# A change to a kernel

A Trainium2 kernel in raw Bass. Each change is traced through the code before it is run; then its result is given, and at the end why.

## The inputs

From the reference program:

~~~python
D_MODEL = 1024
BATCH = 1
SEQ = 256
DEPTH = 2
DEC_BATCH = 8
DEC_SEQ = 4
PAST_LEN = 2048
PAGE_SIZE = 128
A_WIDTH = D_MODEL
A_GROUPS = 8
A_GROUP_DIM = A_WIDTH // A_GROUPS
A_CHUNK = 128
R_HEADS = 4
R_QK_DIM = D_MODEL // R_HEADS
R_V_DIM = 2 * R_QK_DIM
R_QK_WIDTH = R_HEADS * R_QK_DIM
R_V_WIDTH = R_HEADS * R_V_DIM
R_CHUNK = 128
ROPE_BASE = 10000.0
IN_COLS = 2 * A_WIDTH + 2 * R_QK_WIDTH + 2 * R_V_WIDTH + 2 * D_MODEL
N_GROUPS = 4
EXPERTS_PER_GROUP = 8
N_EXPERTS = N_GROUPS * EXPERTS_PER_GROUP
TOP_K = 2
EXPERT_DIM = 256
EPS = 1e-6
kernel_name = "hybrid_gmlp_retention_hmoe_decode_step"
_drawn_inputs = setup_inputs
def setup_inputs(seed: int = 0) -> dict:
    key = jax.random.key(seed)
    ks = jax.random.split(key, 24)
    nrm = jax.random.normal
    D = D_MODEL
    f32 = jnp.float32
    return {
        "x_prompt": nrm(ks[0], (BATCH, SEQ, D), f32),
        "x_sample": nrm(ks[1], (DEC_BATCH, DEC_SEQ, D), f32),
        "state_ret": 0.05 * nrm(ks[2], (DEPTH, DEC_BATCH, R_HEADS, R_QK_DIM, R_V_DIM), f32),
        "c_prompt": nrm(ks[3], (BATCH, D), f32),
        "c_sample": nrm(ks[4], (DEC_BATCH, D), f32),
        "w_mod": 0.5 * D ** -0.5 * nrm(ks[5], (DEPTH, D, 6 * D), f32),
        "b_mod": 0.02 * nrm(ks[6], (DEPTH, 6 * D), f32),
        "norm1_g": 1.0 + 0.02 * nrm(ks[7], (DEPTH, D), f32),
        "w_in": D ** -0.5 * nrm(ks[8], (DEPTH, D, IN_COLS), f32),
        "ln_v_g": 1.0 + 0.02 * nrm(ks[9], (DEPTH, A_WIDTH), f32),
        "ln_v_b": 0.02 * nrm(ks[10], (DEPTH, A_WIDTH), f32),
        "w_s": A_CHUNK ** -0.5 * nrm(ks[11], (DEPTH, A_GROUPS, A_CHUNK, A_CHUNK), f32),
        "b_s": 1.0 + 0.02 * nrm(ks[12], (DEPTH, A_GROUPS, A_CHUNK), f32),
        "w_a_out": A_WIDTH ** -0.5 * nrm(ks[13], (DEPTH, A_WIDTH, D), f32),
        "w_b_out": R_V_WIDTH ** -0.5 * nrm(ks[14], (DEPTH, R_V_WIDTH, D), f32),
        "w_o": D ** -0.5 * nrm(ks[15], (DEPTH, D, D), f32),
        "norm2_g": 1.0 + 0.02 * nrm(ks[16], (DEPTH, D), f32),
        "w_router_group": D ** -0.5 * nrm(ks[17], (DEPTH, D, N_GROUPS), f32),
        "b_router_group": 0.01 * nrm(ks[18], (DEPTH, N_GROUPS), f32),
        "w_router_expert": D ** -0.5 * nrm(ks[19], (DEPTH, D, N_EXPERTS), f32),
        "b_router_expert": 0.01 * nrm(ks[20], (DEPTH, N_EXPERTS), f32),
        "w_gate": D ** -0.5 * nrm(ks[21], (DEPTH, N_EXPERTS, D, EXPERT_DIM), f32),
        "w_up": D ** -0.5 * nrm(ks[22], (DEPTH, N_EXPERTS, D, EXPERT_DIM), f32),
        "w_down": EXPERT_DIM ** -0.5 * nrm(ks[23], (DEPTH, N_EXPERTS, EXPERT_DIM, D), f32),
        "final_g": 1.0 + 0.02 * nrm(jax.random.fold_in(key, 99), (D,), f32),
    }
def setup_inputs(seed=0):
    import zlib
    import numpy as np
    out = dict(_drawn_inputs(seed))
    spreads = {}
    factors = {'ln_v_g': 2.761,
     'ln_v_b': 2.86,
     'b_s': 7.474,
     'norm2_g': 3.329,
     'b_router_group': 8.0,
     'b_router_expert': 6.963,
     'final_g': 2.856}
    for name, (base, spread) in spreads.items():
        noise = np.random.default_rng([zlib.crc32(name.encode()), seed]).standard_normal(out[name].shape)
        drawn = base * np.exp(spread * noise) if base else spread * noise
        out[name] = __import__('jax').numpy.asarray(drawn.astype(out[name].dtype))
    for name, factor in factors.items():
        out[name] = (out[name] * factor).astype(out[name].dtype)
    return out
~~~

## The kernel

This version passes the check below. Parts that the changes do not touch are left out, as marked.

~~~python
import math
from contextlib import ExitStack
import numpy as np
import concourse.bass as bass
from concourse import mybir
D = 1024
SEQ = 256
DEPTH = 2
NB, NT = 8, 4
NS = NB * NT
TOK = SEQ + NS
PAST = 2048
P = 128
KT = D // P
HEADS, DK, DV = 4, 256, 512
QKW, VW = HEADS * DK, HEADS * DV
GROUPS, PER_GROUP, FE = 4, 8, 256
NE = GROUPS * PER_GROUP
ROWS = 1 + NB
EPS = 1e-6
SLOT = 4096
RING = 4
CAP = 64
OCAP = 128
PACK = 2 * TOK
HGW = PACK + OCAP
SORTED = -(-PACK // P)
PAIRS = NE // 2
NOVER = (2 * TOK) // (CAP + 1)
MODS = 12
SLOT_STEPS = (
    [("mod", i) for i in range(MODS)] + [(kind, i) for kind in ("v", "u", "ga", "a", "q", "k") for i in range(2)]
    + [("vr", i) for i in range(4)] + [("gr", i) for i in range(4)] + [("st", i) for i in range(NB)]
    + [("gb", 0), ("gb", 1)] + [("b", i) for i in range(4)] + [("o", 0), ("o", 1)]
)
SLOT_OF = {s: n for n, s in enumerate(SLOT_STEPS)}
TOKEN_SLOTS = len(SLOT_STEPS)
MOE_SLOTS = NE // 2 * 3
LAYER_SLOTS = TOKEN_SLOTS + MOE_SLOTS
AHEAD = 6
LATE_FINAL = [(1, 2, 3), (1, 2, 3)]
def layer_steps(l):
    early = (
        [("mod", (0, 0)), ("mod", (0, 2)), ("fold", "first"), ("scale", "low"), ("affine", "low")]
        + [("va", "p0"), ("mod", (0, 1)), ("va", "p1"), ("mod", (0, 3)), ("va", "s"), ("fold", "start"), ("scale", "high"), ("affine", "high")]
    ) if l == 0 else [("affine", 1)]
    begin = [("rstd", 1)] + early
    gmlp = (
        [("v", 0), ("v", 1), ("u", 0), ("lnfold", 0), ("u", 1), ("lnfold", 1), ("mix", 0), ("mix", 1), ("ga", 0)]
# ... lines 50 to 56 stand in the diff
        spread += [step] + late[n:n + 1]
        if n == min(len(late), len(columns) - 1):
            spread += [("fold", "token"), ("scale", 2)]
    retention = (
        [("kts", 0), ("scs", 0), ("kt", 0), ("sc", 0)]
        + [("gr", 0), ("st", 0), ("gr", 1), ("st", 1), ("gr", 2), ("st", 2), ("gr", 3), ("st", 3)]
        + [("r1", 0), ("gb", 0), ("st", 4), ("y", 0), ("f", 0), ("fout", 0), ("kt", 1), ("sc", 1), ("st", 5), ("r1", 1), ("y", 1)]
        + [("kt", 2), ("sc", 2), ("st", 6), ("r1", 2), ("y", 2), ("kt", 3), ("sc", 3), ("st", 7), ("r1", 3), ("y", 3)] + ([] if 3 in LATE_FINAL[l] else [("f", 3), ("fout", 3)])
        + [("ysum", 0), ("gb", 1), ("bts", 0)] + [("bt", i) for i in range(8)]
        + [("gc", 1)] + [("b", i) for i in range(4)]
    )
    ahead = [("mod", (1, i)) for i in range(4)] if l == 0 else [("mod", (1, 10)), ("mod", (1, 11))]
# ... lines 69 to 75 stand in the diff
    return begin + gmlp + spread + retention + route
STEPS = [layer_steps(l) for l in range(DEPTH)]
LAST_MODS = [[("mod", (1, i)) for i in range(4, AHEAD)], []]
GROUPS_OF_MODS = {
# ... lines 80 to 88 stand in the diff
YBANK = 7
RIDE = P + NS
SEVEN_KINDS = ("u", "ga", "a", "q", "k", "vr", "gr")
SEVEN_TILES = ["m1", "m3", "c11", "m5", "m6", "m7", "m4"]
def seven(step):
    kind, i = step
    return kind in SEVEN_KINDS or kind == "b" or step == ("v", 1)
SEVEN_AT = {s: n for n, s in enumerate((l, s) for l in range(DEPTH) for s in STEPS[l] if seven(s))}
BENT_AT = {s: n for n, s in enumerate((l, s) for l in range(DEPTH) for s in STEPS[l] if seven(s) and s[0] in ("v", "u", "ga", "gr"))}
def tiles_of(step, l):
    kind, i = step
    if seven(step):
        return (["s"] if kind in ("v", "vr", "gr") else []) + SEVEN_TILES
    if kind in ("v", "vr", "gr"):
        return ["p0", "p1", "s"]
    if step == ("gb", 1):
        return ["c0", "c1"]
    if kind == "gc":
        return ["c2", "c3"]
    if kind in ("gb", "o"):
        return ["c0", "c1", "c2", "c3"]
    if kind == "mod":
        return ["modp"]
    if kind == "st":
        return [f"{dt}{h}" for dt in range(2) for h in range(HEADS)]
    if kind == "r1":
        return ["y0"]
    if kind == "y":
        return ["y1"]
    if kind == "f":
        return ["f0", "f1"]
    if kind == "htok":
        return ["lgt"] + [f"h{j}" for j in range(6)]
    if kind == "place":
        return ["pos", "cnt"]
    if kind == "gather":
        return [f"s{t}{half}" for t in range(SORTED) for half in range(2)]
    if kind in ("va", "ysum", "offsets", "ssq", "scale", "affine", "fold", "rstd", "busy", "fout"):
        return []
    if kind == "logits":
        return ["lg"]
    if kind == "ob":
        return ["ob"]
    return ["t"]
TILES, used = {}, [0] * 8
def use(key, b):
    TILES[key] = (b, used[b])
    used[b] += 1
turn, waiting = 0, None
def use_fold(b=None):
    global turn, waiting
    if waiting is not None:
        use((*waiting, "modt"), turn % 7 if b is None else b)
        turn += b is None
    waiting = None
for _l in range(DEPTH):
    if _l == 0:
        use((0, "ss1"), YBANK)
    for _s in STEPS[_l]:
        if _s[0] == "ssq":
            use((_l, "ss2"), YBANK)
        if _s == ("st", 0):
            use((_l, "ysample"), YBANK)
        for _t in tiles_of(_s, _l):
            if _t == "c11":
                use((_l, _s, _t), TILES[_l, _s, "m1"][0])
                continue
            use((_l, _s, _t), turn % 7)
            turn += 1
        if _s[0] == "mod" or _s[0] == "fold" and waiting is not None and FOLD_OF[waiting[1][1]][0:2] == (_l, _s[1]):
            use_fold(YBANK if _s in (("fold", "next"), ("fold", "gate")) else None)
        if _s[0] == "mod":
            waiting = (_l, _s)
    for _p in range(PAIRS):
        late = [("bc0", 2), ("bc1", 1), ("bc2", 3)] if _p == 0 else []
        for _t, _b in [("gu", _p % 2)] + late + [("t", 2), ("y0", 3), ("y1", 4)]:
            use((_l, ("pair", _p), _t), _b)
        if _p == PAIRS - 1:
            for _n, _s in enumerate(LAST_MODS[_l]):
                use((_l, _s, "modp"), _n)
# ... lines 169 to 174 left out
for _l in range(DEPTH):
    for _s in STEPS[_l]:
        kind, i = _s
        if kind == "mod":
# ... lines 179 to 183 left out
        elif _s in SLOT_OF and (_l, _s) not in LOADS:
# ... lines 185 to 198 left out
MOD_TURN = {m: n for n, m in enumerate(key[1][1] for key in LOADS if key[1][0] == "mod")}
# ... lines 200 to 205 left out
def row_of(key):
    l, step = key
    if step[0] == "mod":
        m, i = step[1]
        return m * LAYER_SLOTS + SLOT_OF["mod", i]
# ... lines 211 to 215 left out
for _name, _width in [
# ... lines 217 to 219 left out
    ("zeta", HEADS), ("zeta0", HEADS), ("zetas", NB), ("iota", PACK), ("iota4", 4), ("iota8", 8), ("iota32", NE),
# ... lines 221 to 239 left out
def constants():
# ... lines 241 to 274 left out
    put("iota", np.broadcast_to(np.arange(PACK), (P, PACK)))
# ... lines 276 to 301 left out
def build(nc, stream, consts, params, x_in, c_in, gfin, y_out, state_out, state_sample_out, v_out):
    f32, i32 = mybir.dt.float32, mybir.dt.int32
    ALU, ACT, AX = mybir.AluOpType, mybir.ActivationFunctionType, mybir.AxisListType
    with ExitStack() as ctx:
# ... lines 306 to 321 left out
        work = sb("work", [P, WORK])
# ... lines 323 to 339 left out
        sorted_rows = [nc.dram_tensor(f"sorted_rows{l}", (PACK, D), f32).ap() for l in range(DEPTH)]
# ... lines 341 to 396 left out
        place = [0]
        def X(*shape):
            at = place[0]
            place[0] += int(np.prod(shape))
# ... lines 401 to 404 left out
        place[0] = KT * P + SLOT
        square = {1: W(place[0], KT, TOK), 2: W(SG_AT, KT, TOK)}
        hg = X(KT, HGW)
        ot1, ot2 = W(place[0], NOVER, NE), W(place[0] + NOVER * NE, NOVER, NE)
        pick12, above = W(place[0] + 2 * TOK, 2, 3, NE), W(place[0] + 2 * TOK + NOVER * NE, 3, NE)
# ... lines 410 to 418 left out
        xs.append(W(place[0], KT, P))
# ... lines 420 to 426 left out
        assert place[0] <= WORK
# ... lines 428 to 502 left out
        def wait_made(eng, key):
            b, u = TILES[key]
            eng.wait_ge(acc_ready[b], u + 1)
            return ps[b]
# ... lines 507 to 545 left out
        def _(sp):
# ... lines 547 to 563 left out
            for n in range(RING, len(LOADS)):
# ... lines 565 to 571 left out
                if LOADS[n][1] == ("pair", 0, 2):
                    layer = LOADS[n][0]
                    sp.wait_ge(sorted_stored, (layer + 1) * 16 * 6)
                    for t in range(SORTED):
                        rows = min(P, PACK - t * P)
# ... lines 577 to 596 left out
        def _(pool):
# ... lines 598 to 608 left out
            for l in range(DEPTH):
# ... lines 610 to 620 left out
                for step in STEPS[l]:
# ... lines 622 to 654 left out
                    elif kind == "place":
# ... lines 656 to 668 left out
                with pool.If(number > 0):
                    pool.wait_ge(sorted_stored, (l + 1) * 16 * 6)
                    wait_made(pool, (l, ("gather", 0), f"s{SORTED - 1}1"))
# ... lines 672 to 686 left out
        def _(pe):
# ... lines 688 to 817 left out
            for l in range(DEPTH):
                for step in STEPS[l]:
                    kind, i = step
                    if kind == "mod":
                        if l == 0 and step == ("mod", (0, 0)):
# ... lines 823 to 988 left out
                    elif kind == "busy":
# ... lines 990 to 992 left out
                    elif kind == "place":
# ... lines 994 to 1006 left out
                    elif kind == "ob":
                        pe.wait_ge(counts_ready, l * 3 + 2)
                        out = wait_free(pe, (l, step, "ob"))
                        mm(out[:, 0:NE], nn[0:NE, :], C("tri")[0:NE, 0:NE], True, True)
                        mm(out[:, NE:2 * NE], nbb[0:NE, :], C("tri")[0:NE, 0:NE], True, True)
                        made(mm(out[:, 2 * NE:3 * NE], nbb[0:NE, :], C("tri_incl")[0:NE, 0:NE], True, True), (l, step, "ob"))
                    elif kind == "gather":
                        for t in range(SORTED):
                            rows = min(P, PACK - t * P)
# ... lines 1016 to 1023 left out
                for p in range(PAIRS):
# ... lines 1025 to 1037 left out
                    if p == 0:
# ... lines 1039 to 1045 left out
                        with pe.If(number > 0):
                            wait_reads(pe, tiles(l, ("gather", 0), tiles_of(("gather", 0), l)) + tiles(l, pair, ["bc0", "bc1", "bc2"]))
# ... lines 1048 to 1107 left out
        def _(act):
# ... lines 1109 to 1114 left out
            def store_final(l, h):
                wait_reads(act, tiles(l, ("f", h), ("f0", "f1")))
# ... lines 1117 to 1151 left out
            def windows(l, p):
                if p == 0:
                    act.wait_ge(offsets_ready, l + 1)
                    wait_reads(act, tiles(l, ("gather", 0), [f"s{t}{half}" for t in range(3) for half in range(2)]))
                if p == 1:
                    wait_reads(act, tiles(l, ("gather", 0), [f"s{t}{half}" for t in range(3, SORTED) for half in range(2)]))
                    act.wait_ge(tables_ready, l + 1)
                at = [act.value_load(offi[0:1, 2 * p + q:2 * p + q + 1], min_val=0, max_val=PACK) for q in range(2)]
                for q in range(2):
                    last = apply(xs_of(p)[:, :, CAP * q:CAP * q + CAP], hg[:, :, bass.ds(at[q], CAP)], ACT.Copy)
# ... lines 1162 to 1166 left out
            for l in range(DEPTH):
                n_var = 3
                for step in STEPS[l]:
                    kind, i = step
                    if kind == "mod":
# ... lines 1172 to 1206 left out
                        for name in tiles_of(step, l):
                            out = wait_made(act, (l, step, name))
                            taken(apply(sgb[:, 4 * i + int(name[1]), :], out[:, 0:TOK], ACT.Sigmoid), (l, step, name))
                    elif kind in ("a", "q", "k", "b"):
                        first_partial(l, step)
                    elif kind == "vr":
                        if i == 0:
                            act.wait_ge(v_stored, l * 16 + 16)
                        out = wait_made(act, (l, step, "s"))
                        taken(apply(vrs[:, i * P:i * P + P], out[:, 0:P], ACT.Copy), (l, step, "s"))
                        first_partial(l, step)
                        wait_made(act, (l, step, "c11"))
                        taken(apply(parts_of(step)[0], out_of(l, step, "c11"), ACT.Copy), (l, step, "c11"))
                    elif kind == "gr":
                        out = wait_made(act, (l, step, "s"))
                        taken(apply(sgs[:, i * P:i * P + P], out[:, 0:P], ACT.Silu), (l, step, "s"))
                        first_partial(l, step)
                        bend(l, step, parts_of(step), ACT.Silu)
                    elif kind == "st" and i >= 1:
                        store_state(l, i - 1)
                    elif kind == "kts":
                        out = wait_made(act, (l, step, "t"))
                        taken(apply(kzs[:, :], out[:, 0:DK], ACT.Copy), (l, step, "t"))
                    elif kind == "kt":
                        out = wait_made(act, (l, step, "t"))
                        keys = (kz if i < 2 else kz_late[:, i - 2, :, :])
                        apply(keys[:, 0, :], out[:, 0:DK], ACT.Copy, scale=C("zeta0")[:, i:i + 1])
                        taken(apply(keys[:, 1, :], out[:, DK:2 * DK], ACT.Copy, scale=C("zeta")[:, i:i + 1]), (l, step, "t"))
                    elif kind in ("r1", "y"):
                        if kind == "r1":
                            if i >= 1 and i - 1 not in LATE_FINAL[l]:
                                store_final(l, i - 1)
                        c = 0 if kind == "r1" else 1
                        wait_reads(act, [(l, step, f"y{c}")])
                        act.wait_ge(rstd_ready, l * VARS + n_var + 1)
                        rows = sg[:, c, i * DV:i * DV + DV]
                        apply(rows, rows, ACT.Copy, scale=rstd[:, n_var % 2:n_var % 2 + 1]).then_inc(b_ready, 1)
                        n_var += 1
                    elif kind == "fout":
                        finals = [n for name, n in STEPS[l] if name == "fout"]
                        same = [n for n in finals[:finals.index(i)] if n % 2 == i % 2]
                        if same:
                            act.wait_ge(rf_stored, l * (16 * HEADS) + 16 * (finals.index(same[-1]) + 1))
                        for dt in range(2):
                            key = (l, ("f", i), f"f{dt}")
                            out = wait_made(act, key)
                            taken(apply(rf[:, i % 2, dt, :], out[:, :], ACT.Copy), key)
                        if i in LATE_FINAL[l]:
                            store_final(l, i)
                    elif kind == "ysum":
                        if 3 not in LATE_FINAL[l]:
                            store_final(l, 3)
                        store_state(l, NB - 1)
                        wait_reads(act, [(l, "ysample")])
                        act.wait_ge(rstd_ready, l * VARS + n_var + 1)
                        apply(sgs, sgs, ACT.Copy, scale=rstd[:, n_var % 2:n_var % 2 + 1]).then_inc(b_ready, 1)
                        n_var += 1
                    elif kind == "bts":
                        out = wait_made(act, (l, step, "t"))
                        for c in range(4):
                            dst = bT.rearrange("p (h c) t -> p h c t", c=4)[:, :, c, SAMPLES]
                            last = apply(dst, cut(out[:, c * P:c * P + P], HEADS, NS), ACT.Copy)
                        taken(last, (l, step, "t"))
                    elif kind == "bt" and i % 2 == 0:
                        out = wait_made(act, (l, step, "t"))
                        tt, q = i // 4, i % 4
                        taken(apply(bT[:, 4 * q:4 * q + 4, tt * P:tt * P + P], cut(out[:, :], 4, P), ACT.Copy), (l, step, "t"))
                    elif kind == "o":
                        if i == 0:
                            load_sqrt()
                        for f in range(4 * i, 4 * i + 4):
                            square_of(norm_of(l, 2), f)
                    elif kind == "logits":
                        out = wait_made(act, (l, step, "lg"))
                        apply(lgs[0:36, 0:2, :], cut(out[0:36, 0:SEQ], 2, P), ACT.Identity, bias=R("br")[0:36, :])
                        copies = cut(out[0:36, SAMPLES], 1, NS).broadcast_to([36, 4, NS])
                        taken(apply(cut(lgs[0:36, 2, :], 4, NS), copies, ACT.Identity, bias=R("br")[0:36, :]), (l, step, "lg"))
                    elif kind == "htok":
                        for j in range(6):
                            out = wait_made(act, (l, step, f"h{j}"))
# ... lines 1287 to 1299 stand in the diff
                                windows(l, 0)
                            for half in range(2):
                                out = wait_made(act, (l, step, f"s{t}{half}"))
                                taken(apply(hg[:, 4 * half:4 * half + 4, t * P:t * P + rows], cut(out[:, :], 4, P)[:, :, 0:rows], ACT.Copy), (l, step, f"s{t}{half}"))
                assert n_var == VARS
                act.wait_ge(tables_ready, l + 1)
                first = act.value_load(novi[0:1, 0:1], min_val=0, max_val=DEPTH * NOVER)
                number = act.value_load(novi[0:1, 1:2], min_val=0, max_val=NOVER)
                for p in range(PAIRS):
                    pair = ("pair", p)
                    out = wait_made(act, (l, pair, "gu"))
                    silu_gate(out[:, :], hid[:, :, :], 4).then_inc(silu_ready, 1)
                    if p == 0:
                        for tt, rows in TTILES:
                            out = wait_made(act, (l, pair, f"bc{tt}"))
                            taken(apply(rows4[:, :, tt * P:tt * P + rows], cut(out[:, 0:4 * rows], 4, rows), ACT.Copy), (l, pair, f"bc{tt}"))
                        with act.If(number > 0):
                            wait_reads(act, tiles(l, ("gather", 0), [f"s{t}{half}" for t in range(3, SORTED) for half in range(2)]))
                            with act.Fori(0, number) as n:
                                o = first + n
                                at = act.value_load(otab[0:1, 3, bass.ds(n, 1)], min_val=0, max_val=PACK)
                                act.wait_ge(over_gu_made, o + 1)
                                apply(xs[0][:, :, :], hg[:, :, bass.ds(at, OCAP)], ACT.Copy).then_inc(over_xs_ready, 1)
                                act.wait_ge(over_gu_made, o + 2)
                                silu_gate(ps[2][:, :], over_hid, 4).then_inc(over_hidden, 1)
                                act.wait_ge(over_hidden, o * TURNS + 4)
                                apply(hidT[:, :], ps[3][:, 0:2 * P], ACT.Copy).then_inc(over_hidden, 1)
                                act.wait_ge(over_down_made, o + 2)
                                apply(yslot[:, 0:512], ps[4][:, :], ACT.Copy).then_inc(over_hidden, 1)
                    elif p + 2 < PAIRS:
                        windows(l, p + 2)
                    out = wait_made(act, (l, pair, "t"))
                    taken(apply(hidT[:, :], out[:, 0:2 * P], ACT.Copy), (l, pair, "t"))
                    if p == 0:
                        windows(l, 1)
                    out = wait_made(act, (l, pair, "y0"))
                    taken(apply(yslot[:, 0:512], out[:, :], ACT.Copy), (l, pair, "y0"))
                    if p == 0:
                        windows(l, 2)
                for step in LAST_MODS[l][0:1]:
                    mod_out(l, step)
                load_sqrt()
                for f in range(KT):
                    square_of(norm_of(l + 1, 1), f)
                root((l + 1, "ss1"))
                for step in LAST_MODS[l][1:]:
                    mod_out(l, step)
        @block.vector
        def _(dve):
            def settle():
                dve.drain()
            def moments_of(parts, n, l):
                if n >= 2:
                    dve.wait_ge(rstd_ready, l * VARS + n - 1)
                for m, ap in enumerate(parts):
                    dve.bn_stats(stats[:, m, :], ap)
                settle()
                dve.bn_aggr(moments[:, n % 2, :], stats[:, 0:len(parts), :]).then_inc(var_ready, 1)
            def layer_norm(rows, n, l, gain, offset):
                dve.wait_ge(rstd_ready, l * VARS + n + 1)
                m = n % 2
                dve.tensor_scalar(rows, rows, moments[:, m, 0:1], rstd[:, m:m + 1], ALU.subtract, ALU.mult)
                settle()
                dve.tensor_tensor(rows, rows, gain, ALU.mult)
                settle()
                dve.tensor_tensor(rows, rows, offset, ALU.add).then_inc(ln_ready, 1)
            def by_sequence(ap):
                return ap[:, :, SAMPLES].rearrange("p k (b t) -> p k b t", t=NT)
            def of_rows(ap):
                k = ap.shape[1]
                return ap[:, :, 1:ROWS].rearrange("p k (b o) -> p k b o", o=1).broadcast_to([P, k, NB, NT])
            waiting = []
            def take_mod(group=None):
                if not waiting or group is not None and FOLD_OF[waiting[0][1][1]][0:2] != group:
                    return
                key = (*waiting.pop(), "modt")
                l, i = key[1][1]
                bias = (R("bmod") if l == 0 else bias_next)[:, 4 * i:4 * i + 4].rearrange("p (f o) -> p f o", o=1).broadcast_to([P, 4, ROWS])
                dst = mod_of(l)[:, 4 * i:4 * i + 4, :]
                parts = wait_made(dve, key)[:, :].rearrange("p (c j r) -> p c r j", c=4, j=4)[:, :, 0:ROWS, :]
# ... lines 1380 to 1481 left out
                    key = (l, ("pair", p), f"c{ft}")
                    out = wait_made(dve, key)
                    taken(dve.tensor_tensor(hT[:, ft, :], hT[:, ft, :], out[:, 0:TOK], ALU.add), key)
            def spread(ap, n):
                return ap.rearrange("p (t o) -> p t o", o=1).broadcast_to([ap.shape[0], ap.shape[1], n])
            def over_tokens(ap):
                return ap.rearrange("p (o n) -> p o n", o=1).broadcast_to([P, 3, ap.shape[1]])
            def first_largest(best, index, hot, values, work_, iota):
                n = iota.shape[1]
                dve.tensor_reduce(best, values, op=ALU.max, axis=AX.X)
                settle()
                dve.tensor_tensor(work_, values, spread(best, n), ALU.is_equal)
                settle()
                dve.tensor_tensor(work_, work_, over_tokens(iota), ALU.mult)
                settle()
                dve.tensor_reduce(index, work_, op=ALU.min, axis=AX.X)
                settle()
                if hot is not None:
                    dve.tensor_tensor(hot, over_tokens(iota), spread(index, n), ALU.is_equal)
                    settle()
            best, gi, gsum, gw, m1, i1, i2 = (col[:, n, :] for n in range(7))
            delta, ex, m2, den = (col[:, n, :] for n in range(7, 11))
            i12, e12 = col[:, 5:7, :], col[:, 11:13, :]
            def choose(l):
                key = (l, ("htok", 0), "lgt")
                out = cut(wait_made(dve, key)[:, 0:192], 3, 64)
                groups = out[:, :, 0:GROUPS]
                first_largest(best, gi, g4b, groups, g4, C("iota4"))
                dve.tensor_tensor(g4, groups, spread(best, GROUPS), ALU.subtract).then_inc(exp_in, 1)
                experts = out[:, :, GROUPS:36].rearrange("p t (g e) -> p t g e", g=GROUPS)
                hot = g4b.rearrange("p t (g o) -> p t g o", o=1).broadcast_to([P, 3, GROUPS, PER_GROUP])
                taken(dve.tensor_tensor(prod.rearrange("p t (g e) -> p t g e", g=GROUPS), experts, hot, ALU.mult), key)
                settle()
                dve.tensor_reduce(ein, prod.rearrange("p t (g e) -> p t e g", g=GROUPS), op=ALU.add, axis=AX.X)
                settle()
                first_largest(m1, i1, oh8, ein, oh8b, C("iota8"))
                dve.scalar_tensor_tensor(e2, oh8, -3.0e38, ein, ALU.mult, ALU.add)
                settle()
                first_largest(m2, i2, None, e2, oh8b, C("iota8"))
                gi2 = cut(gi, 1, 3).broadcast_to([P, 2, 3])
                dve.scalar_tensor_tensor(e12, gi2, float(PER_GROUP), i12, ALU.mult, ALU.add)
                settle()
                every = C("iota32").rearrange("p (a b e) -> p a b e", a=1, b=1).broadcast_to([P, 2, 3, NE])
                each = e12.rearrange("p c (t o) -> p c t o", o=1).broadcast_to([P, 2, 3, NE])
                dve.tensor_tensor(oh12, every, each, ALU.is_equal)
                dve.tensor_tensor(pick12, every, each, ALU.is_gt)
                settle()
                dve.tensor_tensor(cnt, oh1, oh2, ALU.add)
                dve.tensor_tensor(above, pick12[:, 0, :, :], pick12[:, 1, :, :], ALU.add).then_inc(counts_ready, 1)
                dve.tensor_tensor(delta, m2, m1, ALU.subtract).then_inc(exp_in, 1)
            def places(l):
                key = (l, ("place", 0), "pos")
                out = wait_made(dve, key)
                pos = out[:, 0:3 * NE].rearrange("p (a t e) -> p a t e", a=1, e=NE)
                dve.tensor_tensor(pick12, pos.broadcast_to([P, 2, 3, NE]), oh12, ALU.mult)
                settle()
                dve.tensor_reduce(packed, pick12, op=ALU.add, axis=AX.X)
                settle()
                dve.tensor_copy(cut(packed_rows[:, :], 2, 3), packed).then_inc(packed_ready, 1)
                taken(dve.tensor_copy(prod, cut(out[:, 0:3 * NE], 3, NE)), key)
                key = (l, ("place", 0), "cnt")
                out = wait_made(dve, key)
                dve.tensor_copy(nn[0:NE, :], out[0:NE, 0:1].broadcast_to([NE, P]))
                dve.tensor_scalar(diff[0:NE, 0:1], out[0:NE, 0:1], float(CAP), None, ALU.is_gt)
                taken(dve.tensor_scalar(diff[0:NE, 1:2], out[0:NE, 0:1], float(CAP + OCAP), None, ALU.is_gt), key)
                settle()
                dve.tensor_tensor(diff[0:NE, 2:3], diff[0:NE, 0:1], diff[0:NE, 1:2], ALU.add)
                settle()
                dve.tensor_copy(nbb[0:NE, :], diff[0:NE, 2:3].broadcast_to([NE, P])).then_inc(counts_ready, 1)
                dve.wait_ge(exp_out, l * 2 + 1)
                dve.tensor_reduce(gsum, eg, op=ALU.add, axis=AX.X)
                settle()
                dve.reciprocal(gw, gsum)
                dve.wait_ge(exp_out, l * 2 + 2)
                dve.tensor_scalar(den, ex, 1.0, None, ALU.add)
                settle()
                dve.reciprocal(den, den)
                settle()
                dve.tensor_tensor(vals[:, :, 2], den, gw, ALU.mult)
                settle()
                dve.tensor_tensor(vals[:, :, 3], vals[:, :, 2], ex, ALU.mult)
                wait_made(dve, (l, ("htok", 0), "h5"))
                dve.memset(hT[:, :, :], 0.0)
                dve.memset(hg[:, :, PACK:HGW], 0.0)
            def offsets(l):
                key = (l, ("ob", 0), "ob")
                out = wait_made(dve, key)
                taken(dve.tensor_copy(obe, cut(out[:, 0:3 * NE], 3, NE)), key)
                settle()
                dve.tensor_copy(offi[:, :], obe[0:1, 0, :]).then_inc(offsets_ready, 1)
                dve.tensor_tensor(slots, prod, over_tokens(obe[:, 0, :]), ALU.subtract)
                settle()
                dve.tensor_scalar(diff, obe[:, 1, :], float(OCAP), float(NE * CAP - CAP), ALU.mult, ALU.add)
                dve.tensor_scalar(picked, slots, float(CAP), None, ALU.is_ge)
                settle()
                dve.tensor_tensor(diff, diff, C("base32"), ALU.subtract)
                settle()
                dve.tensor_tensor(picked, picked, over_tokens(diff), ALU.mult)
                dve.tensor_tensor(slots, slots, over_tokens(C("base32")), ALU.add)
                settle()
                dve.tensor_tensor(slots, slots, picked, ALU.add)
                settle()
                for n, one in enumerate((oh1, oh2)):
                    dve.tensor_tensor(picked, slots, one, ALU.mult)
                    settle()
                    dve.tensor_reduce(vals[:, :, n], picked, op=ALU.add, axis=AX.X)
                    settle()
                dve.wait_ge(rf_stored, (l + 1) * 16 * HEADS)
                for tt, rows in TTILES:
                    eye = C("ident")[0:rows, 0:rows].rearrange("p (o t) -> p o t", o=1).broadcast_to([rows, 4, rows])
                    last = dve.tensor_tensor(diag[0:rows, 4 * tt:4 * tt + 4, 0:rows], eye, spread(vals[0:rows, tt, :], rows), ALU.mult)
                last.then_inc(counts_ready, 1)
                def over_blocks(ap):
                    return ap.rearrange("p (o e) -> p o e", o=1).broadcast_to([1, NOVER, NE])
                number = C("novr")[0:1, :].rearrange("p (o e) -> p o e", e=1).broadcast_to([1, NOVER, NE])
                dve.tensor_tensor(ot1[0:1, :, :], over_blocks(obe[0:1, 1, :]), number, ALU.is_le)
                dve.tensor_tensor(ot2[0:1, :, :], over_blocks(obe[0:1, 2, :]), number, ALU.is_gt)
                settle()
                dve.tensor_tensor(ot1[0:1, :, :], ot1[0:1, :, :], ot2[0:1, :, :], ALU.mult)
                settle()
                dve.tensor_scalar(rowoff[0:1, :], obe[0:1, 1, :], float(-OCAP), float(CAP), ALU.mult, ALU.add)
                settle()
                dve.tensor_tensor(rowoff[0:1, :], rowoff[0:1, :], obe[0:1, 0, :], ALU.add)
                settle()
                for n, table in enumerate((C("gurow"), C("drow"), C("dhalf"), rowoff)):
                    dve.tensor_tensor(ot2[0:1, :, :], ot1[0:1, :, :], over_blocks(table[0:1, :]), ALU.mult)
                    settle()
                    dve.tensor_reduce(otf[0:1, n, :], ot2[0:1, :, :], op=ALU.add, axis=AX.X)
                    settle()
                dve.scalar_tensor_tensor(otf[0:1, 3, :], C("novr")[0:1, :], float(OCAP), otf[0:1, 3, :], ALU.mult, ALU.add)
                settle()
                dve.tensor_copy(otab[:, :, :], otf[0:1, :, :])
                dve.tensor_tensor(novf[:, 0:1], novf[:, 0:1], novf[:, 1:2], ALU.add)
                settle()
                dve.tensor_copy(novf[:, 1:2], obe[0:1, 2, NE - 1:NE])
                settle()
                dve.tensor_copy(novi[:, :], novf[:, :])
                dve.tensor_copy(slotcol[:, :], C("slotcol"))
                settle()
                dve.nop().then_inc(tables_ready, 1)
            for s in (over_gu_made, over_hidden, over_down_made, over_sum_taken):
                dve.sem_inc(s, 1)
            dve.wait_ge(setup_done, 2)
            for l in range(DEPTH):
                n_var = 3
                for step in STEPS[l]:
                    kind, i = step
                    if kind == "mod":
                        if l == 0 and step == ("mod", (0, 0)):
                            dve.wait_ge(head_loaded, 48)
                        take_mod()
                        waiting.append((l, step))
                    elif kind == "fold":
                        take_mod((l, i))
                    elif kind == "scale":
                        scale(l, i)
                    elif kind == "rstd":
                        if step == ("rstd", 1) and l == 0:
                            dve.wait_ge(x_loaded, 16)
                            invert((0, "ss1"))
                            samples(l, i, 0)
                            for k in range(KT):
                                prompt(k)
                        else:
                            invert((l, f"ss{i}"))
                            for k in range(KT):
                                prompt(k)
                                if k < 3:
                                    settle()
                                    samples(l, i, k)
                            if i == 1:
                                for last in LAST_MODS[l - 1]:
                                    waiting.append((l - 1, last))
                                    take_mod()
                    elif kind == "affine":
                        if i in ("low", "high"):
                            for part_n in (1, 2):
                                samples(l, i, part_n)
                                settle()
                    elif step == ("v", 0):
                        dve.wait_ge(affine_ready, norm_of(l, 1) * KT + KT)
                        token_sums(hT, sums_h)
                    elif step == ("u", 0):
                        join(l, step, *parts_of(step)[1:])
                    elif step == ("u", 1):
                        turn_weights(l, step)
                        layer_norm(vn[:, 1, :], 1, l, R("lng"), R("lnb"))
                        join(l, step, *parts_of(step)[1:])
                    elif kind == "ga":
                        turn_weights(l, step)
                        if i == 1:
                            token_sums(uT, sums_u)
                        join(l, step, *parts_of(step)[1:])
                    elif kind == "vr":
                        if i == 0:
                            dve.wait_ge(v_stored, l * 16 + 16)
                        turn_weights(l, step)
                        join(l, step, *parts_of(step)[1:])
                    elif kind == "gr":
                        turn_weights(l, step)
                        join(l, step, *parts_of(step)[1:])
                    elif step == ("v", 1):
                        turn_weights(l, step)
                        join(l, step, *parts_of(step)[1:])
                        turn_first(l, ("u", 0))
                        dve.wait_ge(rest_loaded, 32)
                        dve.wait_ge(params_loaded[l], 16)
                        for tt in range(2):
                            settle()
                            wait_reads(dve, [(l, ("v", 0), f"p{tt}")])
                            dve.wait_ge(bent, BENT_AT[l, step] + 1)
                            moments_of([vn[:, tt, 0:512], vn[:, tt, 512:1024]], tt, l)
                        settle()
                        wait_reads(dve, [(l, ("v", s), "s") for s in range(2)])
                        dve.bn_stats(stats[:, 0, :], work[:, VV_AT + 2 * D:VV_AT + 2 * D + 2 * P])
                        settle()
                        dve.bn_aggr(moments[:, 2, :], stats[:, 0:1, :]).then_inc(fold_ready, 1)
                        turn_rest(l, ("u", 0))
                        layer_norm(vn[:, 0, :], 0, l, R("lng"), R("lnb"))
                    elif step == ("lnfold", 0):
# ... lines 1702 to 1827 left out
                    elif kind == "place":
# ... lines 1829 to 1894 left out
def kernel(**inputs):
# ... lines 1896 to 1909 left out
    for l in range(DEPTH):
        for (kind, i), n in SLOT_OF.items():
            if kind == "mod":
# ... lines 1913 to 1988 left out
~~~

## The check

Each version is built for the chip and then run in the instruction-level simulator with its race detector on. The run must end, and the outputs must be finite and agree with the reference within bounds. A version can fail by a data race, a semaphore race, a deadlock, NaN or inf, wrong values, a read of memory that it has not written, or a refusal by the build. The simulator fills memory that was never written with NaN and refuses most reads of bytes that still belong to an earlier tile.

## Change 1, to the kernel above

~~~diff
--- before.py
+++ after.py
@@ -50,7 +50,7 @@
         + [("mix", 2), ("mix", 3)] + [("mixs", j) for j in range(4)]
         + [("ga", 1), ("a", 0), ("a", 1)]
     )
-    late = [("mod", (l, i)) for i in (range(4, MODS) if l == 0 else range(AHEAD, 10))]
+    late = [("mod", (l, i)) for i in (range(4, MODS) if l == 0 else range(AHEAD + 2, 10))]
     columns = [(kind, i) for kind in ("q", "k") for i in range(2)] + [("vr", i) for i in range(4)]
     spread = []
     for n, step in enumerate(columns):
@@ -69,7 +69,7 @@
     group = ("fold", "next" if l == 0 else "gate")
     route = (
         [("ssq", 2), ("o", 0), ("o", 1), ahead[0], ("rstd", 2), ahead[1], ("f", 2), ("affine", 2), ("fout", 2), ("logits", 0), ("htok", 0)]
-        + ([("f", 1), ("fout", 1), ("place", 0), ahead[2], ahead[3], ("ob", 0), ("f", 3), ("fout", 3), ("busy", 9)] if l == 0
+        + ([("f", 1), ("fout", 1), ("place", 0), ahead[2], ahead[3], ("ob", 0), ("f", 3), ("fout", 3), ("mod", (1, AHEAD)), ("mod", (1, AHEAD + 1))] if l == 0
            else [("f", 3), ("fout", 3), ("place", 0), ("f", 1), ("fout", 1), ("ob", 0), ("busy", 19)])
         + [("gather", 0), ("offsets", 0), group]
     )
@@ -80,9 +80,9 @@
     (0, "first"): [(0, 0), (0, 2)],
     (0, "start"): [(0, 1), (0, 3)],
     (0, "token"): [(0, i) for i in range(4, MODS)],
-    (1, "token"): [(1, i) for i in range(AHEAD, 10)],
+    (1, "token"): [(1, i) for i in range(AHEAD + 2, 10)],
     (1, "gate"): [(1, 10), (1, 11)],
-    (0, "next"): [(1, i) for i in range(4)],
+    (0, "next"): [(1, i) for i in range(4)] + [(1, AHEAD), (1, AHEAD + 1)],
     (0, "last"): [(1, i) for i in range(4, AHEAD)],
 }
 FOLD_OF = {m: (l, name, n) for (l, name), group in GROUPS_OF_MODS.items() for n, m in enumerate(group)}
@@ -1287,13 +1287,14 @@
                             tt, half = j // 2, j % 2
                             rows = TTILES[tt][1]
                             taken(apply(htok[0:rows, tt, half * 512:half * 512 + 512], out[0:rows, :], ACT.Copy), (l, step, f"h{j}"))
-                    elif kind == "gather":
+                    elif kind == "ob":
                         for n in range(2):
                             act.wait_ge(exp_in, l * 2 + n + 1)
                             if n == 0:
                                 apply(eg, g4, ACT.Exp).then_inc(exp_out, 1)
                             else:
                                 apply(col[:, 8, :], col[:, 7, :], ACT.Exp).then_inc(exp_out, 1)
+                    elif kind == "gather":
                         for t in range(SORTED):
                             rows = min(P, PACK - t * P)
                             if t == 3:
~~~

### Trace

1. The diff, hunk by hunk.
 - `late`: layer 1's spread loses mods (1,6) and (1,7), leaving (1,8) and (1,9).
 - `route`, layer 0: `("busy", 9)` becomes mods (1,6), (1,7), adding two `modp` and two `modt` turns plus two loads.
 - `GROUPS_OF_MODS`: (1,"token") shrinks to 8, 9; (0,"next") grows to 0..3, 6, 7.
 - ACT: the two Exp instructions, with their `exp_in` waits and `exp_out` increments, move from `gather` to `ob`.

2. Is each layer 1 mod produced exactly once? `ahead` gives 0..3, the new steps 6 and 7, `LAST_MODS` 4 and 5, `late` 8 and 9, layer 1's `ahead` 10 and 11. That is twelve. The groups match, so `FOLD_OF` has no duplicate. `row_of` gives `m * LAYER_SLOTS + SLOT_OF["mod", i]`, which does not depend on the issuing layer, so the right weight row is named. Closed.

3. Does the fold bookkeeping agree? At mod (1,6) DVE's `take_mod()` takes (1,3); at (1,7) it takes (1,6); at `("fold", "next")` it takes (1,7), since `FOLD_OF[...][0:2]` is (0,"next"). `use_fold` makes the same choices, the last one on `YBANK`. `waiting` is then empty when `("rstd", 1)` of layer 1 appends the last mods. Closed.

4. Layer 1 spread: `len(late)` is 2, so at n = 2 the list gets `("k",0)`, the fold and `("scale",2)`. Mods 8 and 9 sit at n = 0 and 1, before it. If the six D-wide parts are two 512-column halves each, in order (shift, scale, gate, twice), 8 and 9 are the second scale; 6 and 7 the second shift, already present. `params_loaded[l]` is waited for by DVE at `("v", 1)`, earlier than this scale. Closed as far as the printed lines go; `scale` itself is left out.

5. Could the moved Exp wait for ever? `choose` increments `exp_in` after `g4` and after `delta`, with nothing from `ob` needed. In `places`, DVE releases `pos`, `cnt` and increments `counts_ready` before `dve.wait_ge(exp_out, l * 2 + 1)`. For l = 0 ACT waits for 1 and 2, for l = 1 for 3 and 4, the same values as before. ACT reaches `ob` after mods (1,2), (1,3).

6. Bank turns in layer 0, with x for `pos`: `cnt` x+1, modp(1,2) x+2, modt(1,1) x+3, modp(1,3) x+4, modt(1,2) x+5, `ob` x+6, f3 x+7 and x+8, modp(1,6) x+9, modt(1,3) x+10, modp(1,7) x+11, modt(1,6) x+12, gather x+13 to x+22. Up to x+6 no bank repeats one within place..ob. The preceding `htok`, f1 tiles are held by ACT or DVE consumers that come before Exp.

7. x+10 reuses the bank of modt(1,1), which DVE takes only after `places`, so after `exp_out`. With Exp left at `gather`, ACT would stand at modp(1,7) while PE waited for DVE. Now ACT passes `ob` first: Exp runs, DVE leaves `places`, takes (1,1), (1,2), and PE proceeds. x+12 reuses modt(1,2), taken at DVE's mod (1,3) step. The cycle is broken by `elif kind == "ob":`.

8. x+13, the first gather tile, reuses `ob`'s bank, released by `taken` in `offsets`. DVE gets there after taking modt(1,6), which PE makes before gather. `offsets` also waits `rf_stored` at `(l + 1) * 16 * HEADS`; the last store is issued by ACT at `fout` 3, before the new mods. DVE waits for no gather tile there, so no cycle appears.

9. Does Exp race with its operands? `g4` and `delta` are written before `exp_in`; `eg` and `ex` are read after `exp_out`. ACT is a strict FIFO, and the earlier position only shortens the interval. Overlap of `eg` with other scratch rests on omitted allocations; the same goes for the mod staging rows.

10. Does writing mods 6, 7 early clobber layer 0's? `mod_of` is left out. Even with one shared buffer, layer 0's second shift is consumed by `("affine", 2)`, upstream of `logits` and `htok`, which DVE has waited on in `choose`. `bias_next` already serves (1,0)..(1,3); its load is unseen.

11. Loads: the layer 0 pair loads shift by two ring slots. SP's test is by name, `== ("pair", 0, 2)`, with its load four earlier now mod (1,6), which PE consumes without waiting for pairs. `sorted_stored` comes from `place`, not from pairs. Removing `busy` removes no tile, as `tiles_of` gives it none.

12. No fault is found. The riskiest place is the bank reuse at x+10 against DVE blocked on `exp_out`; the Exp at `ob` closes it. Residual risk lies in omitted aliases and ring-slot assumptions. The forecast is a pass.

Verdict before the run: it passes the check (chance of passing: 79 in 100).

### Result

The version failed with a data race.

~~~text
RaceCondition: Single-core race (core 0)
WRITE(work) without proper synchronization with prior op READ(work) which is PE instruction #2015, but this WRITE is only synchronized with PE instructions through #2005.
Prior Instruction I-3717 :  PE Matmult wait:S[acc_free1]>=48 out=[dt.float32@ps1_set:[[512, 128], [1, 512]]] in=[dt.float32@work_set+8448:[[16128, 128], [1, 512]], dt.float32@prm_set+704:[[5281, 128], [1, 128]]] start_tensor_calc=True stop_tensor_calc=False tile_size=(128, 128) tile_position=(0, 0) 
Current Instruction I-12029 : DVE Memset out=[dt.float32@work_set+5696:[[16128, 128], [704, 8], [1, 128]]] mode=Const constant=0 
~~~

## Trying a fix

The write, `work_set+5696` with `[704, 8], [1, 128]`, is `dve.memset(hg[:, :, PACK:HGW], 0.0)` in `places`: `hg` starts at 1024 + 4096 = 5120, plus PACK 576. Its fifth run, 8512 to 8639, lies in the matmul's read of 8448 to 8959. That matmul, PE #2015, is likely layer 0's `("f", 3)`, reading value rows. The memset waits only for PE through #2005. At `gather`, Exp followed `fout` 3, so `exp_out` also ordered the memset behind that read. `elif kind == "ob":` puts Exp before layer 0's `("f", 3)` and drops that order. Exp must follow the last `fout`, yet precede mod (1,7). `finals[-1]` gives both layers that place: 3, then 1. A wait at the memset alone would leave Exp's own writes early.

~~~diff
--- before.py
+++ after.py
@@ -1254,4 +1254,11 @@
                         if i in LATE_FINAL[l]:
                             store_final(l, i)
+                        if i == finals[-1]:
+                            for n in range(2):
+                                act.wait_ge(exp_in, l * 2 + n + 1)
+                                if n == 0:
+                                    apply(eg, g4, ACT.Exp).then_inc(exp_out, 1)
+                                else:
+                                    apply(col[:, 8, :], col[:, 7, :], ACT.Exp).then_inc(exp_out, 1)
                     elif kind == "ysum":
                         if 3 not in LATE_FINAL[l]:
@@ -1288,11 +1295,4 @@
                             rows = TTILES[tt][1]
                             taken(apply(htok[0:rows, tt, half * 512:half * 512 + 512], out[0:rows, :], ACT.Copy), (l, step, f"h{j}"))
-                    elif kind == "ob":
-                        for n in range(2):
-                            act.wait_ge(exp_in, l * 2 + n + 1)
-                            if n == 0:
-                                apply(eg, g4, ACT.Exp).then_inc(exp_out, 1)
-                            else:
-                                apply(col[:, 8, :], col[:, 7, :], ACT.Exp).then_inc(exp_out, 1)
                     elif kind == "gather":
                         for t in range(SORTED):
~~~

ACT waits for both tiles of the last `f` before Exp, so `exp_out` orders the memset after the value-row reads in both layers. PE reaches `("f", 3)` without DVE leaving `places`: its banks come from `pos` and `cnt`, released before the `exp_out` wait. Exp still precedes the new mods, so the bank cycle stays broken. The counts are unchanged. The remaining risk is a hidden alias of mods (1,6) and (1,7) in left-out lines; a pass is likely. Chance of passing: 77 in 100.

The patched version passed the check.

The run bears out the missing order; the patched version was not run on a chip. The patch cures the fault and gives up only the place at `ob`: Exp, and what DVE does after `exp_out`, again wait for layer 0's `("f", 3)`. "Exp must follow the last `fout`" is too strong: `wait_made(dve, (l, ("f", 3), "f1"))` before the `hg` memset would order it too. No printed line shows that Exp's own writes share bytes with that matmul's operands; the lines that place `eg` and `col` are left out. PE's `f` code is left out as well: that the matmul is layer 0's `("f", 3)` fits the pass, and that it reads value rows was a guess.

## Why change 1 failed

The deciding rule is that engines run in parallel and are ordered only through semaphores, as the Trainium skill's page "Trainium Architecture — The Big Picture" states. Before the change, one chain protected these bytes: PE's `f` tiles, ACT's `wait_made` in `fout`, Exp, then `dve.wait_ge(exp_out, l * 2 + 1)`. A chip could zero part of the matmul's operand before PE reads it and, if that matmul is `("f", 3)`, store a wrong final state (not run).

The trace in hindsight. Step 9 is where it went wrong. It asked only whether Exp's operands race and concluded "the earlier position only shortens the interval". The interval also carried ordering: everything ACT had waited for before `exp_out`. Step 7 saw "DVE leaves `places`" as the benefit and never read what follows the `exp_out` waits there, above all the two memsets. Step 12's forecast of a pass rests on both.

The printed code shows the loss. `wait_made(dve, (l, ("htok", 0), "h5"))` covers nothing later than `htok`, and `hg = X(KT, HGW)` sits in the shared `work` scratch. The late memset therefore called for asking which pending reader still used those bytes.

Layer 1 kept its order even in the failing version, since `("f", 3)` and `("f", 1)` both precede `("ob", 0)`. The bank counts of steps 6 to 8 recount correctly. Step 7's broken cycle stands in the patched version too, where Exp still precedes the two new mods.

To carry over. When a signalling instruction is moved earlier on its engine, list every wait it used to follow, then check each read and write after the receiver's wait, above all memsets of shared scratch, against the accesses those waits covered.
